# A change to a kernel

A Trainium2 kernel in raw Bass. Each change is traced through the code before it is run; then its result is given, and at the end why.

## The inputs

From the reference program:

~~~python
D_MODEL = 1024
BATCH = 1
SEQ = 256
DEPTH = 2
HEAD_DIM = 64
N_HEADS = D_MODEL // HEAD_DIM
SB_HEADS = N_HEADS // 4
DIL_HEADS = N_HEADS - SB_HEADS
DIL_PATTERNS = ((128, 1), (512, 4), (2048, 16))
DIL_GROUP_HEADS = DIL_HEADS // len(DIL_PATTERNS)
OUT_WIDTH = (SB_HEADS + DIL_GROUP_HEADS) * HEAD_DIM
BLOCK = 128
N_BUCKETS = 32
MAX_DISTANCE = 2048
D_FF = 2816
RWKV_HEAD = 64
RWKV_HEADS = D_MODEL // RWKV_HEAD
D_DECAY_LORA = 64
D_AAA_LORA = 64
D_GATE_LORA = 160
NORM_EPS = 1e-6
GN_EPS = 64e-5
NEG_INF = -1e30
N_EVEN = (DEPTH + 1) // 2
N_ODD = DEPTH // 2
D_PLE = 256
D_POOL = 512
D_CONV = D_MODEL - D_POOL
POOL_WINDOWS = (2, 4, 8, 16)
N_POOL_GROUPS = len(POOL_WINDOWS)
POOL_GROUP_DIM = D_POOL // N_POOL_GROUPS
CONV_WIDTH = 31
D_IN_PROJ = D_POOL + 2 * D_CONV
D_FF_DENSE = 2816
N_EXPERTS = 8
TOP_K = 2
D_FF_EXPERT = 3584
N_DENSE = (DEPTH + 1) // 2
N_MOE = DEPTH // 2
DEEPNORM_ALPHA = (2.0 * DEPTH) ** 0.25
DEEPNORM_BETA = (8.0 * DEPTH) ** -0.25
def setup_inputs(seed=0):
    out = dict(first_inputs(seed))
    for name, value in second_inputs(seed + 1).items():
        if name != "x":
            out[name + "_2"] = value
    return out
def setup_inputs(seed=0):
    import zlib
    import numpy as np
    out = dict(_drawn_inputs(seed))
    spreads = {}
    factors = {'attn_q_norm': 7.901,
     'attn_k_norm': 7.716,
     'rw_w1': 8.0,
     'rw_w2': 8.0,
     'rw_a2': 2.903,
     'rw_kk': 80.579,
     'rw_lnx_b': 8.0,
     'pool_scale_2': 23.347,
     'conv_b_2': 6.582,
     'conv_ln_g_2': 27.573,
     'conv_ln_b_2': 29.994}
    for name, (base, spread) in spreads.items():
        noise = np.random.default_rng([zlib.crc32(name.encode()), seed]).standard_normal(out[name].shape)
        drawn = base * np.exp(spread * noise) if base else spread * noise
        out[name] = __import__('jax').numpy.asarray(drawn.astype(out[name].dtype))
    for name, factor in factors.items():
        out[name] = (out[name] * factor).astype(out[name].dtype)
    return out
~~~

## The kernel

This version passes the check below. Parts that the changes do not touch are left out, as marked.

~~~python
from contextlib import ExitStack
import numpy as np
import concourse.bass as bass
from concourse import mybir
F32 = mybir.dt.float32
F32R = mybir.dt.float32r
ALU = mybir.AluOpType
ACT = mybir.ActivationFunctionType
AX_X = mybir.AxisListType.X
P = 128
D = 1024
T = 256
KT = D // P
# ... lines 14 to 17 left out
CHUNK = 256
UNIT = KT * CHUNK
HEAD = 64
SB_HEADS = 4
DIL_HEADS = 12
DIL_PATTERNS = ((128, 1), (512, 4), (2048, 16))
N_GROUPS = len(DIL_PATTERNS)
GROUP_HEADS = DIL_HEADS // N_GROUPS
N_BUCKETS = 32
MAX_DISTANCE = 2048
NEG_INF = -1e30
SCALE = HEAD ** -0.5
RW_CHUNK = 64
DECAY_SCALE = -float(np.exp(-0.5))
# ... lines 32 to 37 stand in the diff
RAW_SLOTS = 3
MORE_SLOTS = 2
MORE_RAW_AT = 9 * KT * T
HALVES = 4
HALF = UNIT // 2
LEVELS = (2, 4, 8, 16, 32)
N_RW_MASK = 10
PARAMS = [
    ("ffn_norm", 4 * KT), ("mix_norm", 2 * KT), ("rw_mix", 6 * KT), ("rw_w0", KT), ("rw_a0", KT),
    ("rw_kk", KT), ("rw_ka", KT), ("rw_rk", KT), ("rw_lnx_g", KT), ("rw_lnx_b", KT),
    ("attn_q_norm", 1), ("attn_k_norm", 1), ("pool_scale_2", 8), ("conv_w_2", 2 * CONV_WIDTH * 4),
    ("conv_b_2", 8), ("conv_ln_g_2", 8), ("conv_ln_b_2", 8), ("ln1_g_2", 16), ("ln1_b_2", 16),
# ... lines 50 to 56 left out
CONSTS = [
    ("ident", P), ("ones", P), ("head_ones", P), ("later", P), ("eps_rms", 1), ("eps_gn", 1),
    ("eps_ln", 1), ("one", 1), ("iota", N_EXPERTS), ("restart", T),
# ... lines 60 to 66 left out
def constant_arrays():
    row, col = np.arange(P)[:, None], np.arange(P)[None, :]
    c = np.zeros((P, N_CONST), np.float32)
    def put(name, value):
        at = CONST_AT[name]
# ... lines 72 to 83 left out
    before = (row < col).astype(np.float32)
# ... lines 85 to 104 left out
    return {"consts": c, "stick_mask": stick, "dilated_mask": dil, "rwkv_masks": rw,
            "moe_tables": np.concatenate([(row < col).astype(np.float32), np.broadcast_to(col, (P, P)).astype(np.float32)],
# ... lines 107 to 112 left out
def stream_order():
    order = []
    def several(name, first, n, split=True):
        order.extend((name, i, split) for i in range(first, first + n))
    def ffn(gate, up, down, first, n):
        for i in range(n + 1):
            if i < n:
                order.extend([(gate, first + i, True), (up, first + i, True)])
            if i > 0:
                order.append((down, first + i - 1, True))
    n_ffn, n_expert = D_FF // CHUNK, D_FF_EXPERT // CHUNK
    ffn("ffn_w_gate", "ffn_w_up", "ffn_w_down", 0, n_ffn)
    several("attn_w_in", 0, 12)
    several("attn_w_out", 0, 2)
    ffn("ffn_w_gate", "ffn_w_up", "ffn_w_down", n_ffn, n_ffn)
    ffn("ffn_w_gate", "ffn_w_up", "ffn_w_down", 2 * n_ffn, n_ffn)
    for name, n in (("lora_in", 1), ("lora_out", 1), ("rw_wk", 4), ("rw_wr", 4), ("gate_in", 1), ("gate_out", 1),
                    ("rw_wv", 4), ("rw_wo", 4)):
# ... lines 131 to 141 stand in the diff
            for i in range(N_EXPERTS * n_expert + 1):
                if i < N_EXPERTS * n_expert:
                    several("exp_in_2", 2 * i, 2)
                if i > 0:
                    several("exp_w2_2", i - 1, 1)
        several("ple_w_2", layer, 1)
        several("ple_gate_w_2", 4 * layer, 4)
    return order
class Track:
    def __init__(self, semaphore):
        self.semaphore, self.value, self.count, self.counted = semaphore, {}, 0, False
    def step(self, name):
        self.count += 1
        if self.counted:
            assert self.value[name] == self.count, (name, self.value[name], self.count)
        else:
            assert name not in self.value, name
            self.value[name] = self.count
        return self.semaphore, 1
    def at(self, name):
        return self.semaphore, self.value[name] if self.counted else 1
    def recount(self):
        self.count, self.counted = 0, True
class Uncounted:
    def silent(self, *args, **kwargs):
        return self
    matmul = transpose = activation = copy = mul = tensor_tensor = tensor_scalar = tensor_tensor_scan = silent
# ... lines 169 to 176 left out
class Kernel:
    def __init__(self, nc, ctx, dram, out):
# ... lines 179 to 195 left out
        self.source, self.source_scratch = (hi, lo), (hi_scratch, lo_scratch)
# ... lines 197 to 202 left out
        self.std, self.rstd, self.mean = sb("std", T), sb("rstd", T), sb("mean", T)
        self.crowded = sb("crowded", 1, mybir.dt.int32)
        self.bank = [ctx.enter_context(nc.psum_tensor(f"bank{i}", [P, 512], F32)) for i in range(8)]
# ... lines 206 to 208 left out
        self.w_hi_ready, self.w_ready, self.w_read = sem("weights_hi_ready"), sem("weights_ready"), sem("weights_taken")
        self.raw_taken = track("raw_unit_taken")
# ... lines 211 to 214 left out
        self.src_hi, self.src = track("source_hi_ready"), track("source_ready")
        self.all_src_hi, self.all_src = track("all_source_hi_ready"), track("all_source_ready")
        self.x_added, self.x_normed = track("x_added"), track("x_normed")
        self.norm_sums, self.norm_roots, self.normed = track("norm_sums"), track("norm_roots"), track("normed")
# ... lines 219 to 229 left out
        self.mix_mm, self.mix_act = track("mixer_products_done"), track("mixer_scalar_done")
        self.mix_dve, self.mix_pool = track("mixer_vector_done"), track("mixer_gpsimd_done")
# ... lines 232 to 240 left out
        self.unit = {(name, i): n for n, (name, i, _) in enumerate(stream)}
        self.halves = [(n, s) for n, (_, _, split) in enumerate(stream) if split for s in range(2)]
        self.half = {(*stream[n][:2], s): j for j, (n, s) in enumerate(self.halves)}
# ... lines 244 to 250 left out
        self.slot, self.landing, self.before = [], [], []
# ... lines 252 to 267 left out
    def col(self, name, i=0):
        return self.param[:, PARAM_AT[name] + i:PARAM_AT[name] + i + 1]
    def con(self, name):
        at = CONST_AT[name]
        return self.const[:, at:at + dict(CONSTS)[name]]
    def landed(self, n):
        return self.slot_landed[self.slot[n]], self.landing[n]
    def raw_unit(self, name, i, rows=P, cols=UNIT):
        return self.raw_slots[self.slot[self.unit[name, i]]][0:rows, 0:cols]
    def weights(self, j):
        at = slice((j % HALVES) * HALF, (j % HALVES + 1) * HALF)
        return self.w_hi[:, at], self.w_lo[:, at]
    def taken(self, name, i, part=1):
        return self.w_read, self.half[name, i, part] + 1
def blk(tile, k, w=T):
    return tile[:, k * w:(k + 1) * w]
# ... lines 284 to 289 left out
        before = [j for j, (m, _) in enumerate(k.halves) if m < n]
# ... lines 291 to 296 left out
def split_hi(k, name, i, part=None):
    for j in ahead(k, name, i, part, k.hi_done):
        if k.halves[j][1] == 0:
            k.act.wait_ge(*k.landed(k.halves[j][0]))
        if j >= HALVES:
            k.act.wait_ge(k.w_read, j - HALVES + 1)
        k.act.copy(k.weights(j)[0], raw_half(k, j)).then_inc(k.w_hi_ready, 1)
        k.hi_done = j + 1
def split_lo(k, name, i, part=None):
    for j in ahead(k, name, i, part, k.lo_done):
        hi, lo = k.weights(j)
        k.dve.wait_ge(k.w_hi_ready, j + 1)
        k.dve.tensor_tensor(lo, raw_half(k, j), hi.bitcast(F32), ALU.subtract).then_inc(k.w_ready, 1)
        k.lo_done = j + 1
def split_both(split, k, name, i):
    split(k, name, i, 0)
    split(k, name, i, 1)
def mm(k, dst, lhsT, rhs, start, stop, shared=False):
    return k.pe.matmul(dst, lhsT, rhs, start=start, stop=stop, skip_group_check=shared)
def mm3(k, dst, w, at, src, src_at, start, stop, shared, moving_weights=False):
    for i, (a, b) in enumerate(((0, 0), (0, 1), (1, 0))):
        lhsT, rhs = (src[b][:, src_at], w[a][:, at]) if moving_weights else (w[a][:, at], src[b][:, src_at])
        ins = mm(k, dst, lhsT, rhs, start and i == 0, stop and i == 2, shared)
    return ins
def source_hi(k, fill, i, piece, width=T, src_hi=None):
    src_hi = src_hi or k.src_hi
    k.act.copy(blk(k.source[0], i, width), piece).then_inc(*src_hi.step((fill, i)))
def source_lo(k, fill, i, piece, width=T, src_hi=None, src=None):
    src_hi, src = src_hi or k.src_hi, src or k.src
    k.dve.wait_ge(*src_hi.at((fill, i)))
    k.dve.tensor_tensor(blk(k.source[1], i, width), piece, blk(k.source[0], i, width).bitcast(F32),
                        ALU.subtract).then_inc(*src.step((fill, i)))
def squares_scalar(k, f, z, n_k, ready):
    for i in range(n_k):
        ready(i)
        k.act.activation(blk(k.sq, i), blk(z, i), ACT.Square).then_inc(*k.norm_roots.step((f, "square", i)))
def squares_tensor(k, f, bank, n_k):
    for i in range(n_k):
        k.pe.wait_ge(*k.norm_roots.at((f, "square", i)))
        ins = mm(k, k.bank[bank][:, 0:T], k.con("ones"), blk(k.sq, i), i == 0, i == n_k - 1)
    ins.then_inc(*k.norm_sums.step((f, "square")))
def root_scalar(k, f, bank, n, eps):
    k.act.wait_ge(*k.norm_sums.at((f, "square")))
    k.act.activation(k.std[:, :], k.bank[bank][:, 0:T], ACT.Sqrt, bias=k.con(eps),
                     scale=1.0 / n).then_inc(*k.norm_roots.step((f, "std")))
def root_vector(k, f):
    k.dve.wait_ge(*k.norm_roots.at((f, "std")))
    k.dve.reciprocal(k.rstd[:, :], k.std[:, :]).then_inc(*k.normed.step((f, "rstd")))
    k.dve.wait_ge(*k.normed.at((f, "rstd")))
def rms_vector(k, f, gain, first):
    root_vector(k, f)
    for i in range(KT):
        k.dve.scalar_tensor_tensor(blk(k.xn, i), blk(k.x, i), k.col(gain, first + i), k.rstd[:, :], ALU.mult,
                                   ALU.mult).then_inc(*k.normed.step((f, i)))
def centre_tensor(k, f, z, bank, n_k, ready):
    for i in range(n_k):
        ready(i)
        ins = mm(k, k.bank[bank][:, 0:T], k.con("ones"), blk(z, i), i == 0, i == n_k - 1)
    ins.then_inc(*k.norm_sums.step((f, "mean")))
def centre_scalar(k, f, bank, n_k):
    k.act.wait_ge(*k.norm_sums.at((f, "mean")))
    k.act.mul(k.mean[:, :], k.bank[bank][:, 0:T], 1.0 / (n_k * P)).then_inc(*k.norm_roots.step((f, "mean")))
def centre_vector(k, f, z, n_k):
    k.dve.wait_ge(*k.norm_roots.at((f, "mean")))
    for i in range(n_k):
        k.dve.tensor_tensor(blk(z, i), blk(z, i), k.mean[:, :], ALU.subtract).then_inc(*k.normed.step((f, "centred", i)))
def layer_norm_scalar(k, f, z, bank, n_k):
    centre_scalar(k, f, bank, n_k)
    squares_scalar(k, f, z, n_k, lambda i: k.act.wait_ge(*k.normed.at((f, "centred", i))))
    root_scalar(k, f, bank + 1, n_k * P, "eps_ln")
# ... lines 367 to 369 left out
def layer_norm_vector(k, f, z, n_k):
    centre_vector(k, f, z, n_k)
    root_vector(k, f)
def norm_to_x_scalar(k, f, z, gain, bias, layer):
    layer_norm_scalar(k, f, z, 4, KT)
    for i in range(KT):
        k.act.wait_ge(*k.normed.at((f, "scaled", i)))
        k.act.activation(blk(k.x, i), blk(z, i), ACT.Identity, bias=k.col(bias, layer * KT + i),
                         scale=1.0).then_inc(*k.x_normed.step((f, i)))
def norm_to_x_vector(k, f, z, gain, layer):
    layer_norm_vector(k, f, z, KT)
    for i in range(KT):
        k.dve.scalar_tensor_tensor(blk(z, i), blk(z, i), k.col(gain, layer * KT + i), k.rstd[:, :], ALU.mult,
                                   ALU.mult).then_inc(*k.normed.step((f, "scaled", i)))
def split_x_scalar(k, fill, x_ready, f, src_hi=None):
    for i in range(KT):
        k.act.wait_ge(*x_ready.at((f, i)))
        source_hi(k, fill, i, blk(k.x, i), src_hi=src_hi)
def split_x_vector(k, fill, src_hi=None, src=None):
    for i in range(KT):
        source_lo(k, fill, i, blk(k.x, i), src_hi=src_hi, src=src)
def ffn_tensor(k, f, tr, names, first, n, late=False):
    gate_name, up_name, down_name = names
    src = k.all_src if f == "all" else k.src
    for i in range(n):
        banks = [k.bank[4 + 2 * (i % 2)], k.bank[5 + 2 * (i % 2)]]
        for part, name in ((0, gate_name), (1, up_name)):
            for s in range(2):
                j = k.half[name, first + i, s]
                k.pe.wait_ge(k.w_ready, j + 1)
                w = k.weights(j)
                for b in range(2):
                    if part == 0 and s == 0 and i >= 2:
                        k.pe.wait_ge(*tr.hidden.at((f, i - 2, b, "bank")))
                    if part == 0 and s == 0 and i == 1 and b == 1 and late:
                        k.pe.wait_ge(*k.norm_roots.at((f, "std")))
# ... lines 406 to 459 left out
def ffn_vector(k, f, tr, names, first, n, late=False, scale=None):
    gate_name, up_name, down_name = names
    for i in range(n):
# ... lines 463 to 466 left out
        for b in range(2):
            j = 2 * (i % 2) + b
            piece, bank = blk(k.act_buf, j), k.bank[4 + j]
            if late:
                up = blk(k.xn, j)
# ... lines 472 to 514 left out
def half_ffn_scalar(k, which, before):
    f = f"half{which}"
    for i in range(KT):
# ... lines 518 to 522 left out
        k.act.activation(blk(k.source[0], i), blk(k.x, i), ACT.Copy,
                         scale=k.col("ffn_norm", which * KT + i)).then_inc(*k.src_hi.step((f, i)))
# ... lines 525 to 537 left out
def project_tensor(k, name, i, bank, fill=None, tokens_first=False):
    for s in range(2):
        jh = k.half[name, i, s]
# ... lines 541 to 563 left out
class AttentionTiles:
    def __init__(self, k):
        A = KT * T
        self.Q, self.K, self.V = k.arena[:, 0:A], k.arena[:, A:2 * A], k.arena[:, 2 * A:3 * A]
        at = 3 * A
# ... lines 569 to 579 left out
    def unit(self, i):
# ... lines 581 to 593 left out
        project_tensor(k, "attn_w_in", i, 4 + i % 2, "attn" if i == 0 else None, i == 2 or i >= 9)
# ... lines 595 to 634 left out
        row_product_tensor(k, "attn_w_out", u, k.source, 2 * u,
                           lambda s: k.pe.wait_ge(*k.src.at(("merged", 2 * u + s))), u == 0, u == 1)
def stick_scores_tensor(k, a, h):
    rows, block, bank = slice(HEAD * (h % 2), HEAD * (h % 2) + HEAD), h // 2, k.bank[h]
# ... lines 639 to 643 left out
    bank, soft = k.bank[h], a.slot[h][:, N_LOGIT:2 * N_LOGIT]
# ... lines 645 to 650 left out
    rows, bank, wt = slice(HEAD * (h % 2), HEAD * (h % 2) + HEAD), k.bank[h], a.slot[h][:, 3 * N_LOGIT:4 * N_LOGIT]
# ... lines 652 to 668 left out
        ins = mm(k, k.bank[2 * slot + g // per_bank][:, a0:a0 + n_keys],
                 a.Q[rows, block * T + tt * P:block * T + (tt + 1) * P], a.K[rows, block * T:block * T + n_keys], True, True)
# ... lines 671 to 674 left out
def attention_scalar(k):
# ... lines 676 to 681 left out
    for i in range(12):
# ... lines 683 to 715 left out
        for u in NORM_AFTER.get(i, ()):
# ... lines 717 to 719 left out
            k.act.activation(a.norm_tiles(u)[0], k.bank[6 + u % 2][:, :], ACT.Sqrt, bias=k.con("eps_rms"),
                             scale=1.0 / HEAD).then_inc(*k.at_act.step(("root", u)))
# ... lines 722 to 749 left out
def attention_vector(k):
# ... lines 751 to 755 left out
    for i in range(12):
# ... lines 757 to 778 left out
                k.dve.tensor_tensor(wt, wt, a.smask, ALU.mult).then_inc(*k.at_dve.step(("weights", h)))
        for u in NORM_AFTER.get(i, ()):
            s_s, s_r = a.norm_tiles(u)
            unit = a.unit(u)
# ... lines 783 to 833 left out
        ins = k.pool.tensor_tensor(a.bias[:, j * w3:(j + 1) * w3], a.bias[:, j * w3:(j + 1) * w3], a.dmask, ALU.add)
# ... lines 835 to 840 left out
class RwkvTiles:
    def __init__(self, k):
        A = KT * T
# ... lines 844 to 848 left out
        at = 9 * A + 4 * T
# ... lines 850 to 869 left out
    bank = k.bank[4 + q % 4]
    for j in range(2):
        for kt in range(KT):
# ... lines 873 to 880 left out
        ins = mm(k, k.bank[u][:, j * T:(j + 1) * T], k.con("head_ones"), blk(src, 2 * u + j), True, True)
# ... lines 882 to 902 left out
        for kt in range(KT):
# ... lines 904 to 921 left out
        rwkv_project_tensor(k, "rw_wk", u, q, 2, t.xm[0])
# ... lines 923 to 926 left out
        rwkv_project_tensor(k, "rw_wr", u, q, 0, t.xm[1])
# ... lines 928 to 947 left out
            rwkv_project_tensor(k, "rw_wv", u, q, 3, t.xm[1])
# ... lines 949 to 955 left out
    for kt in range(0, KT, PAIRS):
# ... lines 957 to 968 left out
        for kt in blocks:
# ... lines 970 to 1002 left out
        k.act.activation(unit_of(t.grow, u), unit_of(t.cum, u), ACT.Exp, scale=DECAY_SCALE)
        k.act.activation(unit_of(t.ld, u), unit_of(t.ld, u), ACT.Exp, scale=DECAY_SCALE)
        k.act.activation(unit_of(t.cum, u), unit_of(t.cum, u), ACT.Exp, scale=-DECAY_SCALE)\
# ... lines 1006 to 1025 left out
    for kt in range(0, KT, PAIRS):
# ... lines 1027 to 1042 left out
        for kt in range(KT):
# ... lines 1044 to 1080 left out
        dve.tensor_tensor(kk, kk, inv, ALU.mult).then_inc(*ve.step(("unit", u)))
# ... lines 1082 to 1105 left out
    for kt in range(0, KT, PAIRS):
# ... lines 1107 to 1123 left out
    for kt in range(0, KT, PAIRS):
# ... lines 1125 to 1145 left out
        at = 4 * N_MAT * C
# ... lines 1147 to 1153 left out
        self.S = [t.states[:, (slot * 4 + i) * HEAD:(slot * 4 + i + 1) * HEAD] for i in range(4)]
# ... lines 1155 to 1158 left out
        self.masks, self.kt = t.masks, kt
# ... lines 1160 to 1167 left out
def pair_tensor(k, t, kt, slot):
# ... lines 1169 to 1175 left out
        for i, src in enumerate((z.bt, z.kt_)):
# ... lines 1177 to 1194 left out
    for li, size in enumerate(LEVELS):
# ... lines 1196 to 1209 left out
        elif 1 < li < 4:
            dst, src = (("BH", z.bt), ("KH", z.kt_))[li - 2]
# ... lines 1212 to 1276 left out
def pair_scalar(k, t, kt, slot):
# ... lines 1278 to 1284 left out
    for li, size in enumerate(LEVELS):
        act.wait_ge(*p.at((kt, "x", li)))
        act.copy(half_columns(z.X[li], size, 0), dense(b0[:, 0:N_MAT * C // 2], size)).then_inc(*a.step((kt, "X", li)))
        if 0 < li < 4:
            name, dst = (("Xs", z.Xs), ("BH", z.BH), ("KH", z.KH))[li - 1]
            act.wait_ge(*p.at((kt, name)))
            act.copy(dst, b1[:, 0:T]).then_inc(*a.step((kt, name)))
        yield
        yield
    for n in range(4):
# ... lines 1295 to 1298 left out
        act.copy(z.U[part(c), s * P:(s + 1) * P], b1[part(c), 0:P]).then_inc(*a.step((kt, "U", n)))
        yield
        if n == 0:
            act.wait_ge(*p.at((kt, "S", 1)))
            act.copy(z.S[1], b0[:, 0:HEAD]).then_inc(*a.step((kt, "S", 1)))
        if n == 3:
            act.wait_ge(*p.at((kt, "y_states")))
            act.copy(z.y, b0[:, 0:T]).then_inc(*a.step((kt, "y")))
        yield
    yield
    act.wait_ge(*d.at((kt, "centred")))
# ... lines 1310 to 1312 left out
    act.activation(z.y2, b0[:, 0:T], ACT.Sqrt, bias=k.con("eps_gn"), scale=1.0 / HEAD).then_inc(*a.step((kt, "std")))
    yield
def pair_vector(k, t, kt, slot):
# ... lines 1316 to 1322 left out
        half = 2 * N_MAT * C
# ... lines 1324 to 1330 left out
        for to, at, mask in ((z.Ti, 0, 8), (z.TiT, P, 2)):
# ... lines 1332 to 1334 left out
    dve.tensor_tensor(mats(z.Ti), mats(z.Ti), z.mask(9), ALU.add).then_inc(*d.step((kt, "t", -1)))
    dve.tensor_tensor(mats(z.TiT), mats(z.TiT), z.mask(9), ALU.add).then_inc(*d.step((kt, "TiT")))
    yield
    earlier = finish_vector(k, t, kt - PAIRS, slot) if kt >= PAIRS else None
    for li, size in enumerate(LEVELS):
# ... lines 1340 to 1348 left out
        dve.tensor_tensor(piece, piece, dense(b1[:, 0:N_MAT * C // 2], size), ALU.add).then_inc(*d.step((kt, "tt", li)))
# ... lines 1350 to 1376 left out
        ins = dve.tensor_tensor(piece, z.b[c][:, 0:P].rearrange("p (s t) -> p s t", s=TT), piece, ALU.add)
# ... lines 1378 to 1380 left out
    chained(dve.scalar_tensor_tensor(z.y, b0[:, 0:T], -1.0 / HEAD, z.y, ALU.mult, ALU.add), "centred")
    yield
    if kt >= KT - PAIRS:
        for _ in finish_vector(k, t, kt, slot):
            pass
def finish_vector(k, t, kt, slot):
    z = PairTiles(k, t, kt, slot)
    dve, a, d = k.dve, k.pair_act[slot], k.pair_fin[slot]
    dve.wait_ge(*a.at((kt, "std")))
# ... lines 1390 to 1392 left out
    dve.scalar_tensor_tensor(z.y, z.y, k.col("rw_lnx_g", kt), z.y2, ALU.mult, ALU.mult).then_inc(*d.step((kt, "y_scaled")))
# ... lines 1394 to 1421 left out
TE_TAPS = 13
VP, UP = T + PAD_CONV, T + PAD_POOL
def tap_matrix(k, i):
    at = ARENA - 4 * TE_TAPS * P
    return k.arena[:, at + i * P:at + (i + 1) * P]
def taps_gpsimd(k, layer):
    for i in range(4 * TE_TAPS):
        g, j = i // TE_TAPS, i % TE_TAPS
        ins = k.pool.tensor_scalar(tap_matrix(k, i), k.con("ident"), k.col("conv_w_2", (layer * CONV_WIDTH + j) * 4 + g),
                                   None, ALU.mult)
    ins.then_inc(*k.mix_pool.step((layer, "taps")))
class MixerTiles:
    def __init__(self, k):
        at = 0
        for name, n in (("up", 4 * UP), ("s_a", 4 * UP), ("s_b", 4 * UP), ("vp", 4 * VP), ("val", 4 * T), ("y", 4 * T),
                        ("cat", KT * T), ("inv", 4 * T), ("dd", 4 * T), ("z", KT * T), ("gate", 4 * T)):
            tile = k.arena[:, at:at + n]
            at += n
            if name in ("up", "s_a", "s_b", "vp", "inv", "dd"):
                tile = tile.rearrange("p (g t) -> p g t", g=4)
            if name == "up":
                self.up = tile
            elif name == "s_a":
                self.s_a = tile
            elif name == "s_b":
                self.s_b = tile
            elif name == "vp":
                self.vp = tile
            elif name == "val":
                self.val = tile
            elif name == "y":
                self.y = tile
            elif name == "cat":
                self.cat = tile
            elif name == "inv":
                self.inv = tile
            elif name == "dd":
                self.dd = tile
            elif name == "z":
                self.z = tile
# ... lines 1462 to 1476 stand in the diff
        for j in range(TE_TAPS):
# ... lines 1478 to 1501 stand in the diff
        for c in range(4):
            for k2 in range(2):
                kt = 2 * half + k2
                if c == 0:
                    k.pe.wait_ge(*k.src.at((f, kt)))
                at = k2 * 512 + c * P
# ... lines 1508 to 1530 stand in the diff
        k.act.wait_ge(*k.x_added.at((("ple", 0), KT - 1)))
    k.act.dma_start(t.inv.rearrange("p g t -> p (g t)"), k.dram["inverse_count"]).then_inc(k.inverse_landed, 16)
# ... lines 1533 to 1622 stand in the diff
    k.dve.tensor_tensor(blk(k.source[1], at, 2 * T), piece, blk(k.source[0], at, 2 * T).bitcast(F32), ALU.subtract)\
        .then_inc(*k.src.step((fill, i)))
def mixer_gpsimd(k, layer):
    t = MixerTiles(k)
    if layer == 0:
        k.pool.wait_ge(*k.x_added.at(("rwkv", KT - 1)))
        taps_gpsimd(k, 0)
    else:
        k.pool.wait_ge(*k.x_added.at((("ple", 0), KT - 1)))
    for tile in (t.up, t.s_a, t.s_b):
# ... lines 1633 to 1639 stand in the diff
        k.pool.tensor_tensor(dst[:, i:4, PAD_POOL:UP], cur[:, i:4, PAD_POOL:UP],
                             cur[:, i:4, PAD_POOL - w // 2:UP - w // 2], ALU.add)\
            .then_inc(*k.mix_pool.step((layer, "sum", i)))
        k.pool.wait_ge(*k.mix_pool.at((layer, "sum", i)))
        cur = dst
    k.pool.wait_ge(k.inverse_landed, 16 * (layer + 1))
    for i in range(4):
        ins = k.pool.tensor_tensor(t.dd[:, i, :], t.sums[i][:, i, PAD_POOL:UP], t.inv[:, i, :], ALU.mult)
    ins.then_inc(*k.mix_pool.step((layer, "means")))
    k.pool.wait_ge(*k.mix_pool.at((layer, "means")))
    k.pool.tensor_tensor(t.dd, t.dd, t.up[:, :, PAD_POOL:UP], ALU.subtract).then_inc(*k.mix_pool.step((layer, "dd")))
# ... lines 1651 to 1656 left out
def per_layer_tensor(k, layer):
    row_product_tensor(k, "ple_w_2", layer, k.hidden, 0, lambda s: k.pe.wait_ge(*k.src.at((("p", layer), s))), True, True)
    for u in range(4):
        project_tensor(k, "ple_gate_w_2", 4 * layer + u, 4 + u, ("ln2", layer) if u == 0 else None)
def per_layer_scalar(k, layer):
    A = KT * T
    pT, gate = k.arena[:, 0:2 * T], k.arena[:, A:2 * A]
    k.act.dma_start(pT, k.dram["p_2"][layer]).then_inc(k.p_landed, 16)
    k.act.wait_ge(k.p_landed, 16 * (layer + 1))
    for i in range(2):
        k.act.copy(blk(k.hidden[0], i), blk(pT, i)).then_inc(*k.src_hi.step((("p", layer), i)))
    split_both(split_hi, k, "ple_w_2", layer)
    for u in range(4):
        split_both(split_hi, k, "ple_gate_w_2", 4 * layer + u)
        k.act.wait_ge(*k.taken("ple_gate_w_2", 4 * layer + u))
        k.act.activation(gate[:, 2 * u * T:(2 * u + 2) * T], k.bank[4 + u][:, :], ACT.Sigmoid)\
            .then_inc(*k.ple_act.step((layer, u)))
def per_layer_vector(k, layer):
    A = KT * T
    pT, gate, prod = k.arena[:, 0:2 * T], k.arena[:, A:2 * A], k.arena[:, 2 * A:3 * A]
    for i in range(2):
        k.dve.wait_ge(*k.src_hi.at((("p", layer), i)))
        k.dve.tensor_tensor(blk(k.hidden[1], i), blk(pT, i), blk(k.hidden[0], i).bitcast(F32), ALU.subtract)\
            .then_inc(*k.src.step((("p", layer), i)))
# ... lines 1681 to 1691 left out
class MoeTiles:
    def __init__(self, k):
        A = KT * T
# ... lines 1695 to 1698 left out
        self.earlier, self.ramp = k.arena[:, 6 * A:6 * A + P], k.arena[:, 6 * A + P:6 * A + 2 * P]
# ... lines 1700 to 1707 left out
def route_tensor(k):
    t = MoeTiles(k)
    at = PARAM_AT["router_w_2"]
    for tt in range(TT):
        for kt in range(KT):
# ... lines 1713 to 1718 left out
    ones, bank = k.con("ones"), k.bank[7]
# ... lines 1720 to 1725 left out
    mm(k, bank[:, 2 * E:3 * E], ones, second, False, True).then_inc(*k.route_mm.step("places"))
    k.pe.wait_ge(*k.route_dve.at("crowded"))
def route_scalar(k):
    t = MoeTiles(k)
    A = KT * T
# ... lines 1731 to 1739 left out
def route_vector(k, tile_limit):
# ... lines 1741 to 1743 left out
    for tt in range(TT):
# ... lines 1745 to 1759 left out
        k.dve.tensor_tensor(dif, m2, m1, ALU.subtract).then_inc(*k.route_dve.step(("difference", tt)))
# ... lines 1761 to 1786 left out
    before = k.hi_done, k.lo_done
# ... lines 1788 to 1795 left out
    after = k.hi_done, k.lo_done
# ... lines 1797 to 1800 left out
def all_products_tensor(k, i):
    tr = k.all
    banks = [k.bank[4 + 2 * (i % 2)], k.bank[5 + 2 * (i % 2)]]
    for q in range(4):
        j = k.half[EXPERT_IN, 2 * i + q // 2, q % 2]
        k.pe.wait_ge(k.w_ready, j + 1)
# ... lines 1807 to 1819 left out
        ins.then_inc(k.w_read, 1)
# ... lines 1821 to 1823 left out
        ins = k.pe.transpose(k.bank[6][0:E, tt * P:(tt + 1) * P], t.gates[:, tt * E:(tt + 1) * E], k.con("ident"))
# ... lines 1825 to 1839 left out
def all_scalar(k):
    t = MoeTiles(k)
    k.act.wait_ge(*k.spread_mm.at("turned"))
    k.act.copy(t.gT, k.bank[6][0:E, 0:T]).then_inc(*k.spread_act.step("turned"))
    for e in range(0, E, 2):
        k.act.wait_ge(*k.spread_mm.at(e))
        k.act.copy(t.wide[:, e * T:(e + 2) * T], k.bank[4 + e // 2 % 2][:, :]).then_inc(*k.spread_act.step(e))
# ... lines 1847 to 1849 left out
    for i in range(n):
        for u in (2 * i, 2 * i + 1):
            split_both(split_hi, k, EXPERT_IN, u)
        for b in range(2):
            j = 2 * (i % 2) + b
            piece = blk(k.act_buf, j)
            k.act.wait_ge(*(tr.products.at(("all", i)) if b == 0 else k.taken(EXPERT_IN, 2 * i + 1)))
# ... lines 1857 to 1860 left out
            if i >= 2:
                k.act.wait_ge(*k.taken(EXPERT_DOWN, i - 2))
            k.act.copy(blk(k.hidden[0], j), piece).then_inc(*tr.gates.step(("all", i, b, "hi")))
# ... lines 1864 to 1909 left out
        for half in range(2):
# ... lines 1911 to 1917 left out
        bank = spare_bank(sc.at(("back", e)))
# ... lines 1919 to 1923 left out
        bank = k.bank[4 + n % 2]
# ... lines 1925 to 1937 left out
        bank = spare_bank(ve.at(("hidden", n)))
# ... lines 1939 to 1966 left out
        for half in range(2):
# ... lines 1968 to 1991 left out
def own_scalar(k):
# ... lines 1993 to 1995 left out
    def gather(e, spare):
        q = e % 2
        for half in range(2):
            spare += 1
            k.act.wait_ge(*mt.at(("gathered", e, half)))
            if e >= 2:
                k.act.wait_ge(*k.taken(EXPERT_IN, 2 * (e - 1) * EXPERT_UNITS - 1))
# ... lines 2003 to 2006 left out
        k.act.copy(t.back[q], k.bank[6 + spare % 2][:, 0:T]).then_inc(*sc.step(("back", e)))
        return spare
    def turn(n, spare):
        spare += 1
        k.act.wait_ge(*mt.at(("turned", n)))
        if n >= 2:
            k.act.wait_ge(*k.taken(EXPERT_DOWN, n - 2))
        k.act.copy(blk(k.hidden[0], n % 2), k.bank[6 + spare % 2][:, 0:T]).then_inc(*sc.step(("hidden", n)))
        return spare
    def down(n):
        e, i = divmod(n, EXPERT_UNITS)
        split_both(split_hi, k, EXPERT_DOWN, n)
        if i == EXPERT_UNITS - 1:
            k.act.wait_ge(*k.taken(EXPERT_DOWN, n))
# ... lines 2021 to 2026 left out
        for half in range(2):
# ... lines 2028 to 2033 left out
    for n in range(last + 1):
# ... lines 2035 to 2039 left out
        k.act.wait_ge(*k.taken(EXPERT_IN, 2 * n + 1))
# ... lines 2041 to 2051 left out
def own_vector(k):
# ... lines 2053 to 2055 left out
    def gather(e, spare):
        q = e % 2
        if e >= 2:
            k.dve.wait_ge(*k.taken(EXPERT_IN, 2 * (e - 1) * EXPERT_UNITS - 1))
# ... lines 2060 to 2065 left out
        for half in range(2):
# ... lines 2067 to 2073 left out
    def turn(n, spare):
        spare += 1
        k.dve.wait_ge(*sc.at(("hidden", n)))
        k.dve.tensor_tensor(blk(k.hidden[1], n % 2), k.bank[6 + spare % 2][:, 0:T],
                            blk(k.hidden[0], n % 2).bitcast(F32), ALU.subtract).then_inc(*ve.step(("hidden", n)))
        return spare
    def scatter(e, spare):
        for u in range(4):
# ... lines 2082 to 2085 left out
            k.dve.tensor_tensor(piece, piece, k.bank[6 + spare % 2][:, :], ALU.add).then_inc(*ve.step(("z", e, u)))
        return spare
    k.dve.wait_ge(*k.x_normed.at((("ln1", 1), KT - 1)))
    k.dve.tensor_scalar(t.z, k.x[:, :], ALPHA, None, ALU.mult).then_inc(*ve.step("z"))
# ... lines 2090 to 2112 left out
def tensor_program(k):
# ... lines 2114 to 2121 left out
    ln_to_x_tensor(k, ("ln1", 0), z, lambda c: k.pe.wait_ge(*k.mix_dve.at((0, "z", c))))
# ... lines 2123 to 2126 left out
    ln_to_x_tensor(k, ("ln1", 1), z, lambda c: k.pe.wait_ge(*k.mix_dve.at((1, "z", c))))
# ... lines 2128 to 2131 left out
        for half in range(2):
# ... lines 2133 to 2140 left out
def scalar_program(k):
# ... lines 2142 to 2163 left out
    for q in range(2 * TT):
        k.act.wait_ge(*k.store_mm.at(q))
        k.act.copy(nat[:, q * 512:(q + 1) * 512], k.bank[4 + q][:, :]).then_inc(*k.store_act.step(q))
# ... lines 2167 to 2199 left out
def sync_program(k):
    for n, (name, i, _) in enumerate(k.stream):
        if k.before[n] is not None:
            before_name, before_i, split = k.stream[k.before[n]]
            if split:
                k.sp.wait_ge(k.w_ready, k.half[before_name, before_i, 1] + 1)
            else:
                k.sp.wait_ge(*k.raw_taken.at((before_name, before_i)))
        elif n == 1:
            k.sp.wait_ge(k.x_landed, 32)
        elif n == k.first_wide:
            k.sp.wait_ge(*k.mix_mm.at((1, "taps", 3)))
        src = k.dram[name][i]
        rows, cols = src.shape
        k.sp.dma_start(k.raw_slots[k.slot[n]][0:rows, 0:cols], src).then_inc(k.slot_landed[k.slot[n]], 16)
# ... lines 2215 to 2224 left out
def column_units(w):
    w = np.asarray(w)
    w = w.reshape(-1, KT, P, w.shape[-1] // CHUNK, CHUNK)
    return np.ascontiguousarray(w.transpose(0, 3, 2, 1, 4)).reshape(-1, P, UNIT)
def side_by_side(a, b):
    w = np.stack([column_units(a), column_units(b)], axis=1).reshape(-1, 2, P, KT, CHUNK)
    return np.ascontiguousarray(w.reshape(-1, 2, P, 2, KT // 2, CHUNK).transpose(0, 3, 2, 4, 1, 5)).reshape(-1, P, UNIT)
# ... lines 2232 to 2237 left out
def lay_out(inp):
    d = dict(constant_arrays())
    d["x"] = token_T(inp["x"].reshape(T, D))
    d["p_2"] = np.stack([token_T(inp["p_2"][i].reshape(T, -1)) for i in range(2)])
    cols = []
    for name, n in PARAMS:
        a = np.asarray(inp[name])
        if name in ("attn_q_norm", "attn_k_norm"):
            c = np.concatenate([a.reshape(HEAD, 1)] * 2, axis=0)
        elif name == "router_w_2":
            c = a.reshape(KT, P, N_EXPERTS).transpose(1, 0, 2).reshape(P, -1)
        else:
# ... lines 2250 to 2260 stand in the diff
    d["lora_out"] = np.concatenate([inp["rw_w2"][0], inp["rw_a2"][0]], axis=1)[None]
    g1 = np.asarray(inp["rw_g1"][0])
    d["gate_in"] = column_units(np.pad(g1, ((0, 0), (0, CHUNK - g1.shape[1]))))
    g2 = np.asarray(inp["rw_g2"][0])
    d["gate_out"] = row_units(np.pad(g2, ((0, CHUNK - g2.shape[0]), (0, 0))))
    d["pool_w_2"] = np.ascontiguousarray(np.asarray(inp["pool_w_2"]).transpose(0, 2, 1, 3)).reshape(2, P, 4 * P)
    d["conv_pw_2"] = np.ascontiguousarray(
        np.asarray(inp["conv_pw_2"]).reshape(2, 4, P, 512).transpose(0, 2, 1, 3)).reshape(2, P, UNIT)
    bucket = bucket_of_distance()
    table = np.asarray(inp["rel_bias"])
# ... lines 2271 to 2279 left out
def kernel(**inputs):
# ... lines 2281 to 2284 left out
    dram = {name: nc.dram_tensor(f"in_{name}", a.shape, mybir.dt.from_np(a.dtype), kind="ExternalInput").ap()
# ... lines 2286 to 2290 left out
~~~

## The check

Each version is built for the chip and then run in the instruction-level simulator with its race detector on. The run must end, and the outputs must be finite and agree with the reference within bounds. A version can fail by a data race, a semaphore race, a deadlock, NaN or inf, wrong values, a read of memory that it has not written, or a refusal by the build. The simulator fills memory that was never written with NaN and refuses most reads of bytes that still belong to an earlier tile.

## Change 1, to the kernel above

~~~diff
--- before.py
+++ after.py
@@ -32,6 +32,7 @@
 CONV_WIDTH = 31
 PAD_CONV = CONV_WIDTH - 1
 POOL_WINDOWS = (2, 4, 8, 16)
+IN_ORDER = (0, 1, 2, 4, 3, 5)
 PAD_POOL = 16
 ALPHA = 4.0 ** 0.25
 ARENA = 23296
@@ -131,11 +132,12 @@
         several(name, 0, n, False)
     ffn("ffn_w_gate", "ffn_w_up", "ffn_w_down", 3 * n_ffn, n_ffn)
     for layer in range(2):
-        several("w_in_2", 6 * layer + 2, 4)
-        several("w_in_2", 6 * layer, 2)
+        for u in IN_ORDER:
+            several("w_in_2", 6 * layer + u, 1)
         several("pool_w_2", layer, 1, False)
+        several("w_out_2", 4 * layer, 2)
         several("conv_pw_2", layer, 1)
-        several("w_out_2", 4 * layer, 4)
+        several("w_out_2", 4 * layer + 2, 2)
         if layer == 0:
             ffn("dense_w1_2", "dense_w3_2", "dense_w2_2", 0, n_ffn)
         else:
@@ -1462,15 +1464,20 @@
             else:
                 self.gate = tile
         self.sums = {0: self.s_a, 1: self.s_b, 2: self.s_a, 3: self.s_b}
-IN_ORDER = (2, 3, 4, 5, 0, 1)
 def mixer_tensor(k, layer):
     t = MixerTiles(k)
+    f = ("conv", layer)
     for q, u in enumerate(IN_ORDER):
         if q >= 4:
             k.pe.wait_ge(*k.mix_act.at((layer, "in", q - 4)))
         project_tensor(k, "w_in_2", 6 * layer + u, 4 + q % 4, ("mix", layer) if q == 0 else None)
+    w = k.raw_unit("pool_w_2", layer, P, 4 * P)
+    k.pe.wait_ge(*k.landed(k.unit["pool_w_2", layer]))
+    k.pe.wait_ge(*k.mix_pool.at((layer, "dd")))
+    for g in range(4):
+        ins = mm(k, k.bank[g][:, 0:T], w[:, g * P:(g + 1) * P], t.dd[:, g, :], True, True)
+        ins.then_inc(*(k.mix_mm.step((layer, "pool", g)) if g < 3 else k.raw_taken.step(("pool_w_2", layer))))
     k.pe.wait_ge(*k.mix_pool.at((layer, "taps")))
-    k.pe.wait_ge(*k.mix_pool.at((layer, "zeroed")))
     k.pe.wait_ge(*k.mix_act.at((layer, "in", 3)))
     for g in range(4):
         k.pe.wait_ge(*k.mix_dve.at((layer, "v", g)))
@@ -1478,24 +1485,12 @@
             ins = mm(k, k.bank[6 + g // 2][:, (g % 2) * T:(g % 2 + 1) * T], tap_matrix(k, g * TE_TAPS + j),
                      t.vp[:, g, j:j + T], j == 0, j == TE_TAPS - 1)
         ins.then_inc(*k.mix_mm.step((layer, "taps", g)))
-    n = k.unit["pool_w_2", layer]
-    w = k.raw_unit("pool_w_2", layer, P, 4 * P)
-    k.pe.wait_ge(*k.landed(n))
-    k.pe.wait_ge(*k.mix_pool.at((layer, "dd")))
-    for u in range(2):
-        k.pe.wait_ge(*k.mix_act.at((layer, "in", 4 + u)))
-        for j in range(2):
-            g = 2 * u + j
-            ins = mm(k, k.bank[4 + u][:, j * T:(j + 1) * T], w[:, g * P:(g + 1) * P], t.dd[:, g, :], True, True)
-        ins.then_inc(*(k.mix_mm.step((layer, "pool", 0)) if u == 0 else k.raw_taken.step(("pool_w_2", layer))))
-    f = ("conv", layer)
-    for i in range(4):
-        if i == 0:
-            k.pe.wait_ge(*k.src.at((("pool", layer), 3)))
-        k.pe.wait_ge(*k.mix_dve.at((layer, "y", i)))
-        ins = mm(k, k.bank[4][:, 0:T], k.con("ones"), blk(t.y, i), i == 0, i == 3)
-    ins.then_inc(*k.norm_sums.step((f, "mean")))
+    mixer_out_tensor(k, layer, 0, 0, ("pool", layer))
+    centre_tensor(k, f, t.y, 4, 4, lambda g: k.pe.wait_ge(*k.mix_dve.at((layer, "y", g))))
+    mixer_out_tensor(k, layer, 0, 1, ("pool", layer))
     squares_tensor(k, f, 5, 4)
+    for s in range(2):
+        mixer_out_tensor(k, layer, 1, s, ("pool", layer))
     for half in range(2):
         j = k.half["conv_pw_2", layer, half]
         k.pe.wait_ge(k.w_ready, j + 1)
@@ -1508,23 +1503,19 @@
                 ins = mm3(k, k.bank[6 + c // 2][:, (c % 2) * T:(c % 2 + 1) * T], k.weights(j), slice(at, at + P),
                           k.source, slice((4 + kt) * T, (5 + kt) * T), kt == 0 and c % 2 == 0, kt == 3, True)
         ins.then_inc(k.w_read, 1)
-    for u in range(4):
-        if u >= 2:
-            k.pe.wait_ge(*k.src.at((("point", layer), u - 2)))
-        else:
-            k.pe.wait_ge(*k.norm_roots.at((f, "std")))
+    for v in (2, 3):
         for s in range(2):
-            jh = k.half["w_out_2", 4 * layer + u, s]
-            k.pe.wait_ge(k.w_ready, jh + 1)
-            if u == 0 and s == 1:
-                k.pe.wait_ge(*k.src.at((("point", layer), 1)))
-            for j in range(2):
-                for k4 in range(KT // 2):
-                    kt = s * KT // 2 + k4
-                    ins = mm3(k, k.bank[4 + u][:, j * T:(j + 1) * T], k.weights(jh),
-                              slice(k4 * CHUNK + j * P, k4 * CHUNK + (j + 1) * P), k.source,
-                              slice(kt * T, (kt + 1) * T), kt == 0 and j == 0, kt == KT - 1, True)
-            ins.then_inc(k.w_read, 1)
+            mixer_out_tensor(k, layer, v, s, ("point", layer))
+def mixer_out_tensor(k, layer, v, s, fill):
+    j, kt = k.half["w_out_2", 4 * layer + v, s], 2 * v + s
+    k.pe.wait_ge(k.w_ready, j + 1)
+    k.pe.wait_ge(*k.src.at((fill, kt if v < 2 else kt // 2 - 2)))
+    for c in range(KT):
+        ins = mm3(k, k.bank[c // 2][:, (c % 2) * T:(c % 2 + 1) * T], k.weights(j), slice(c * P, (c + 1) * P),
+                  k.source, slice(kt * T, (kt + 1) * T), kt == 0 and c % 2 == 0, kt == KT - 1, True)
+        if kt == KT - 1 and c % 2 and c < KT - 1:
+            ins.then_inc(*k.mix_mm.step((layer, "out", c // 2)))
+    ins.then_inc(k.w_read, 1)
 def mixer_scalar(k, layer):
     t = MixerTiles(k)
     if layer == 1:
@@ -1533,90 +1524,112 @@
     split_x_scalar(k, ("mix", layer), k.x_added, "half3" if layer == 0 else ("ple", 0))
     for q, u in enumerate(IN_ORDER):
         split_both(split_hi, k, "w_in_2", 6 * layer + u)
-        bank = k.bank[4 + q % 4]
+        bank, two = k.bank[4 + q % 4], slice(2 * (u % 2) * T, 2 * (u % 2) * T + 2 * T)
         k.act.wait_ge(*k.taken("w_in_2", 6 * layer + u))
-        if q < 2:
-            ins = k.act.copy(t.val[:, 2 * q * T:(2 * q + 2) * T], bank[:, :])
-        elif q < 4:
-            ins = k.act.activation(t.gate[:, 2 * (q - 2) * T:(2 * (q - 2) + 2) * T], bank[:, :], ACT.Sigmoid)
+        if u < 2:
+            k.act.wait_ge(*k.mix_pool.at((layer, "zeroed")))
+            ins = k.act.copy(t.up[:, 2 * u:2 * u + 2, PAD_POOL:UP], bank[:, :].rearrange("p (g t) -> p g t", g=2))
+        elif u < 4:
+            ins = k.act.copy(t.val[:, two], bank[:, :])
         else:
-            k.act.wait_ge(*k.mix_pool.at((layer, "zeroed")))
-            ins = k.act.copy(t.up[:, 2 * (q - 4):2 * (q - 4) + 2, PAD_POOL:UP],
-                             bank[:, :].rearrange("p (g t) -> p g t", g=2))
+            ins = k.act.activation(t.gate[:, two], bank[:, :], ACT.Sigmoid)
         ins.then_inc(*k.mix_act.step((layer, "in", q)))
     split_hi(k, "pool_w_2", layer)
-    for u in range(2):
-        k.act.wait_ge(*(k.mix_mm.at((layer, "pool", 0)) if u == 0 else k.raw_taken.at(("pool_w_2", layer))))
-        for j in range(2):
-            g = 2 * u + j
-            k.act.activation(blk(t.cat, g), k.bank[4 + u][:, j * T:(j + 1) * T], ACT.Copy,
-                             scale=k.col("pool_scale_2", layer * 4 + g)).then_inc(*k.mix_act.step((layer, "cat", g)))
-            k.act.wait_ge(*k.mix_act.at((layer, "cat", g)))
-            source_hi(k, ("pool", layer), g, blk(t.cat, g))
+    for g in range(4):
+        k.act.wait_ge(*(k.mix_mm.at((layer, "pool", g)) if g < 3 else k.raw_taken.at(("pool_w_2", layer))))
+        k.act.activation(blk(k.source[0], g), k.bank[g][:, 0:T], ACT.Copy, scale=k.col("pool_scale_2", layer * 4 + g))\
+            .then_inc(*k.src_hi.step((("pool", layer), g)))
     f = ("conv", layer)
-    layer_norm_scalar(k, f, t.y, 4, 4)
+    split_hi(k, "w_out_2", 4 * layer, 0)
+    centre_scalar(k, f, 4, 4)
+    squares_scalar(k, f, t.y, 4, lambda i: k.act.wait_ge(*k.normed.at((f, "centred", i))))
+    split_hi(k, "w_out_2", 4 * layer, 1)
+    root_scalar(k, f, 5, 4 * P, "eps_ln")
+    split_hi(k, "w_out_2", 4 * layer + 1, 0)
     for g in range(4):
         k.act.wait_ge(*k.mix_dve.at((layer, "scaled", g)))
         k.act.activation(blk(t.y, g), blk(t.y, g), ACT.Silu, bias=k.col("conv_ln_b_2", layer * 4 + g), scale=1.0)\
             .then_inc(*k.mix_act.step((layer, "silu", g)))
         k.act.wait_ge(*k.mix_act.at((layer, "silu", g)))
         k.act.copy(blk(k.source[0], 4 + g), blk(t.y, g)).then_inc(*k.src_hi.step((f, g)))
+    split_hi(k, "w_out_2", 4 * layer + 1, 1)
     split_both(split_hi, k, "conv_pw_2", layer)
     k.act.wait_ge(*k.taken("conv_pw_2", layer))
     for u in range(2):
         k.act.copy(blk(k.source[0], 2 + u, 2 * T), k.bank[6 + u][:, :]).then_inc(*k.src_hi.step((("point", layer), u)))
-    for u in range(4):
-        split_both(split_hi, k, "w_out_2", 4 * layer + u)
+    for v in (2, 3):
+        split_both(split_hi, k, "w_out_2", 4 * layer + v)
     norm_to_x_scalar(k, ("ln1", layer), t.z, "ln1_g_2", "ln1_b_2", layer)
+def taps_vector(k, t, layer):
+    for pair in ((0, 1), (2, 3)):
+        for j in range(TE_TAPS, CONV_WIDTH):
+            for g in pair:
+                y, tap = blk(t.y, g), t.vp[:, g, j:j + T]
+                w = k.col("conv_w_2", (layer * CONV_WIDTH + j) * 4 + g)
+                if j == TE_TAPS:
+                    k.dve.wait_ge(*k.mix_dve.at((layer, "v", g)))
+                    ins = k.dve.tensor_scalar(y, tap, w, k.col("conv_b_2", layer * 4 + g), ALU.mult, ALU.add)
+                else:
+                    k.dve.wait_ge(*k.mix_dve.at((layer, "tap", g, j - 1)))
+                    ins = k.dve.scalar_tensor_tensor(y, tap, w, y, ALU.mult, ALU.add)
+                ins.then_inc(*k.mix_dve.step((layer, "tap", g, j)))
+                yield
+def some(steps, n):
+    for _ in range(n):
+        next(steps, None)
 def mixer_vector(k, layer):
     t = MixerTiles(k)
     split_x_vector(k, ("mix", layer))
     k.dve.wait_ge(*k.mix_pool.at((layer, "zeroed")))
+    taps = taps_vector(k, t, layer)
     for q, u in enumerate(IN_ORDER):
-        split_both(split_lo, k, "w_in_2", 6 * layer + u)
-        if q in (2, 3):
+        split_lo(k, "w_in_2", 6 * layer + u, 0)
+        some(taps, 8 if q > 3 else 0)
+        split_lo(k, "w_in_2", 6 * layer + u, 1)
+        some(taps, 8 if q == 4 else 0)
+        if u >= 4:
             k.dve.wait_ge(*k.mix_act.at((layer, "in", q)))
-            for j in range(2):
-                g = 2 * (q - 2) + j
+            for g in (2 * (u - 4), 2 * (u - 4) + 1):
                 k.dve.tensor_tensor(t.vp[:, g, PAD_CONV:VP], blk(t.val, g), blk(t.gate, g), ALU.mult)\
                     .then_inc(*k.mix_dve.step((layer, "v", g)))
-    k.dve.wait_ge(*k.mix_dve.at((layer, "v", 3)))
-    for g in range(4):
-        y = blk(t.y, g)
-        for j in range(TE_TAPS, CONV_WIDTH):
-            w, tap = k.col("conv_w_2", (layer * CONV_WIDTH + j) * 4 + g), t.vp[:, g, j:j + T]
-            if j == TE_TAPS:
-                ins = k.dve.tensor_scalar(y, tap, w, k.col("conv_b_2", layer * 4 + g), ALU.mult, ALU.add)
-            else:
-                ins = k.dve.scalar_tensor_tensor(y, tap, w, y, ALU.mult, ALU.add)
-            ins.then_inc(*k.mix_dve.step((layer, "tap", g, j)))
-            k.dve.wait_ge(*k.mix_dve.at((layer, "tap", g, j)))
-        k.dve.wait_ge(*k.mix_mm.at((layer, "taps", g // 2 * 2 + 1)))
-        k.dve.tensor_tensor(y, y, k.bank[6 + g // 2][:, (g % 2) * T:(g % 2 + 1) * T], ALU.add)\
-            .then_inc(*k.mix_dve.step((layer, "y", g)))
+    some(taps, 2 * (CONV_WIDTH - TE_TAPS) - 24)
     split_lo(k, "pool_w_2", layer)
     for g in range(4):
-        source_lo(k, ("pool", layer), g, blk(t.cat, g))
+        k.dve.wait_ge(*k.src_hi.at((("pool", layer), g)))
+        k.dve.scalar_tensor_tensor(blk(k.source[1], g), k.bank[g][:, 0:T], k.col("pool_scale_2", layer * 4 + g),
+                                   blk(k.source[0], g).bitcast(F32), ALU.mult, ALU.subtract)\
+            .then_inc(*k.src.step((("pool", layer), g)))
+    some(taps, 2 * (CONV_WIDTH - TE_TAPS))
+    split_lo(k, "w_out_2", 4 * layer, 0)
+    for g in range(4):
+        k.dve.wait_ge(*k.mix_mm.at((layer, "taps", g // 2 * 2 + 1)))
+        k.dve.wait_ge(*k.mix_dve.at((layer, "tap", g, CONV_WIDTH - 1)))
+        k.dve.tensor_tensor(blk(t.y, g), blk(t.y, g), k.bank[6 + g // 2][:, (g % 2) * T:(g % 2 + 1) * T], ALU.add)\
+            .then_inc(*k.mix_dve.step((layer, "y", g)))
     f = ("conv", layer)
     k.dve.wait_ge(*k.mix_dve.at((layer, "y", 3)))
-    layer_norm_vector(k, f, t.y, 4)
+    centre_vector(k, f, t.y, 4)
+    split_lo(k, "w_out_2", 4 * layer, 1)
+    root_vector(k, f)
     for g in range(4):
         k.dve.scalar_tensor_tensor(blk(t.y, g), blk(t.y, g), k.col("conv_ln_g_2", layer * 4 + g), k.rstd[:, :], ALU.mult,
                                    ALU.mult).then_inc(*k.mix_dve.step((layer, "scaled", g)))
+    split_lo(k, "w_out_2", 4 * layer + 1, 0)
     for g in range(4):
         k.dve.wait_ge(*k.src_hi.at((f, g)))
         k.dve.tensor_tensor(blk(k.source[1], 4 + g), blk(t.y, g), blk(k.source[0], 4 + g).bitcast(F32), ALU.subtract)\
             .then_inc(*k.src.step((f, g)))
+    split_lo(k, "w_out_2", 4 * layer + 1, 1)
     split_both(split_lo, k, "conv_pw_2", layer)
     for u in range(2):
         source_lo_wide(k, ("point", layer), u, 2 + u, k.bank[6 + u][:, :])
-    for u in range(4):
-        split_both(split_lo, k, "w_out_2", 4 * layer + u)
-        k.dve.wait_ge(*k.taken("w_out_2", 4 * layer + u))
-        for j in range(2):
-            c = 2 * u + j
-            k.dve.scalar_tensor_tensor(blk(t.z, c), blk(k.x, c), ALPHA, k.bank[4 + u][:, j * T:(j + 1) * T], ALU.mult,
-                                       ALU.add).then_inc(*k.mix_dve.step((layer, "z", c)))
+    for v in (2, 3):
+        split_both(split_lo, k, "w_out_2", 4 * layer + v)
+    for c in range(KT):
+        if c % 2 == 0:
+            k.dve.wait_ge(*(k.mix_mm.at((layer, "out", c // 2)) if c < KT - 2 else k.taken("w_out_2", 4 * layer + 3)))
+        k.dve.scalar_tensor_tensor(blk(t.z, c), blk(k.x, c), ALPHA, k.bank[c // 2][:, (c % 2) * T:(c % 2 + 1) * T],
+                                   ALU.mult, ALU.add).then_inc(*k.mix_dve.step((layer, "z", c)))
     norm_to_x_vector(k, ("ln1", layer), t.z, "ln1_g_2", layer)
 def source_lo_wide(k, fill, i, at, piece):
     k.dve.wait_ge(*k.src_hi.at((fill, i)))
@@ -1633,7 +1646,7 @@
         k.pool.memset(tile[:, :, 0:PAD_POOL], 0.0)
     k.pool.memset(t.vp[:, :, 0:PAD_CONV], 0.0).then_inc(*k.mix_pool.step((layer, "zeroed")))
     k.pool.wait_ge(*k.mix_pool.at((layer, "zeroed")))
-    k.pool.wait_ge(*k.mix_act.at((layer, "in", 5)))
+    k.pool.wait_ge(*k.mix_act.at((layer, "in", 1)))
     cur = t.up
     for i, w in enumerate(POOL_WINDOWS):
         dst = t.sums[i]
@@ -2250,11 +2263,11 @@
             c = a.reshape(n, P).T
         cols.append(c)
     d["params"] = np.ascontiguousarray(np.concatenate(cols, axis=1))
-    for name in ("ffn_w_gate", "ffn_w_up", "attn_w_in", "rw_wr", "rw_wk", "rw_wv", "rw_wo", "w_in_2", "w_out_2",
+    for name in ("ffn_w_gate", "ffn_w_up", "attn_w_in", "rw_wr", "rw_wk", "rw_wv", "rw_wo", "w_in_2",
                  "dense_w1_2", "dense_w3_2", "ple_gate_w_2"):
         d[name] = column_units(inp[name])
     d["exp_in_2"] = side_by_side(inp["exp_w1_2"], inp["exp_w3_2"])
-    for name in ("ffn_w_down", "attn_w_out", "dense_w2_2", "exp_w2_2", "ple_w_2"):
+    for name in ("ffn_w_down", "attn_w_out", "dense_w2_2", "exp_w2_2", "ple_w_2", "w_out_2"):
         d[name] = row_units(inp[name])
     k_tiles = lambda w: np.asarray(w).reshape(KT, P, -1).transpose(1, 0, 2).reshape(P, -1)
     d["lora_in"] = np.concatenate([k_tiles(inp["rw_w1"]), k_tiles(inp["rw_a1"])], axis=1)[None]
~~~

### Trace

1. Hunks in order.
 - `IN_ORDER` becomes (0,1,2,4,3,5) and moves to the top.
 - The stream loads w_in in that order, then pool_w, w_out units 0 and 1, conv_pw, w_out 2 and 3.
 - `mixer_tensor`: pool products move before the taps, to banks 0..3. The waits on `zeroed`, `("in", 4 + u)` and `src (("pool", layer), 3)` go. w_out is accumulated by row units in banks 0..3 through `mixer_out_tensor`.
 - `mixer_scalar`: `up` comes first, `cat` is dropped, hi goes straight into `source[0]`, and the w_out splits are spread out.
 - `mixer_vector`: taps come from a generator, pool lo is computed from PSUM, and z is read from banks 0..3.
 - Pool waits on `("in", 1)`.
 - `lay_out`: w_out_2 moves to `row_units`.

2. Input projections. q=0,1 give u=0,1 (banks 4,5, `up`). q=2 is u=2 (bank 6, val 0:2T) and q=3 is u=4 (bank 7, gate 0:2T). q=4 is u=3 (bank 4, val 2T:4T) and q=5 is u=5 (bank 5, gate 2T:4T). Reuse of banks 4 and 5 waits on `("in", q - 4)`. `v` 0,1 at q=3 needs val from q=2; `v` 2,3 at q=5 needs val from q=4. DVE's wait on `("in", q)` covers both through the cumulative count. The stream order matches.

3. Is `up` complete before the GpSimd sums? u=0 and u=1 finish at in 0 and in 1, and ACT waits on `zeroed` before writing the interior. `("in", 1)` is therefore the right count. The PE's lost `zeroed` wait is covered by `(layer, "dd")`, which is later on the same track, and GpSimd itself waited on `zeroed`. Closed.

4. Taps generator. The first pair has 18 × 2 = 36 steps: q=4 takes 8+8, q=5 takes 8, and the rest is 36 − 24 = 12. The second pair takes 36. Each step waits on its own `j - 1`; the first waits on `v`. The last window is j=30, 30:286, which equals VP. `y` is added only after tap 30 and the PE taps of both halves of the bank. Closed by `k.mix_mm.at((layer, "taps", g // 2 * 2 + 1))`.

5. Pool result into source. ACT writes `source[0]` after `taken` of the last w_in unit, so the w_in reads are over. DVE takes bank g × scale − hi: one PSUM input, one SBUF tensor and a pointer scalar, which the Trainium skill's PSUM page allows (at most one tensor input from PSUM). ACT and DVE share bank g only in sequence, through `src_hi`.

6. Layout. A row unit of 2048 columns holds two k-tiles of 1024. Half s of unit v is kt = 2v+s, and `slice(c * P, (c + 1) * P)` picks output block c within HALF = 1024. attn_w_out (512 rows, two units, source index 2u) fits the same form. `row_units` itself is left out.

7. Accumulation flags. At kt=0, c=0 starts bank 0 and clears its bits; c=1 finds bits clear and overwrites; c=2 starts bank 1. Later kt add. conv_pw, mean and squares use banks 4..7, so no start falls into 0..3 midway. kt=7 marks c=1,3,5 on `mix_mm` and c=7 on `w_read`; DVE waits on exactly these. Sums are right.

8. Deadlock? Let J be the first w_out half. PE takes J, mean, J+1, squares, J+2, J+3, then conv_pw. ACT places J before `centre_scalar`, J+1 after the squares, J+2 after the root, J+3 after silu. DVE places them after taps, centring, scaling and source lo. conv_pw J+4 waits for `w_read` J+1, which is the product before the mean. No cycle among the printed calls.

9. Banks 0..3 between the pool reads and the first w_out product. Pool group g fills bank g; ACT reads it for hi, then DVE reads it for lo and steps `src (("pool", layer), g)`. The first call is `mixer_out_tensor(k, layer, 0, 0, ("pool", layer))`, so kt=0, and its waits are `w_ready` J+1 and `src (("pool", layer), 0)`. It then writes every bank: c=0,1 bank 0, c=2,3 bank 1, c=4,5 bank 2, c=6,7 bank 3. The src wait proves only that bank 0 has been read. What protects bank 1 from the start at c=2 while ACT or DVE still reads pool group 1?

10. The only other candidate is `w_ready` J+1. If the low split of J is issued at the printed `split_lo(k, "w_out_2", 4 * layer, 0)`, it stands behind all four pool reads on the FIFO DVE queue and would close the hole. But `split_lo` loops over `ahead(k, name, i, part, k.lo_done)` and keeps a `lo_done` mark, and `split_lo(k, "pool_w_2", layer)` is called for a unit with no halves of its own. With every w_in half already split explicitly, that call has work only if `ahead` runs past the named unit. It stands before the pool reads. The four weight slots allow J there, since J needs only w_in half J−4 consumed. The body of `ahead` is mostly left out, so the distance is not shown. Its name, the marks and this call point to splitting J before the pool reads.

11. In that case, do the PE's earlier waits help? The taps wait on `taps`, `("in", 3)` and `v` g; none follows pool groups 1..3. The `y` waits come with the mean, after the first w_out product. The removed `src (("pool", layer), 3)` wait was the one that covered all groups. The PE taps take long enough that the clash may never occur in time, but no semaphore orders it. The PSUM page says a PE write and an engine read in one bank and quadrant collide, so semaphores must guard by bank.

12. Remaining places. Mean in bank 4 and squares in bank 5 follow `y`, which follows `v` 3 and so in 5: closed. conv_pw over tap banks 6,7 follows all `y` adds through `centred`. Point hi over blocks 4..7 waits on `taken("conv_pw_2", layer)`. z reads of bank c//2 run while PE is on later banks. `first_wide` is set in lines left out; the taps it waits for still precede every w_out product of layer 1.

13. Weighing: arithmetic, layout and progress hold. The riskiest access is the first w_out product over banks 1..3, ordered by a wait for group 0 alone plus a weight count that a running-ahead split would meet too early. The forecast is a data race on those PSUM banks. A pass remains possible if the hidden `ahead` stops at the named half.

Verdict before the run: it fails with a data race (chance of passing: 45 in 100).

### Result

The version failed with a data race.

~~~text
PsumBankConflict: PSUM bank conflict (core 0): PE WRITE(bank1) and the earlier DVE READ(bank1) both use PSUM bank 1, partitions 0-31, and nothing orders them: the earlier instruction is DVE instruction #1294 and engine PE is only synchronized with DVE instructions through #1293.
Prior Instruction I-47744 : DVE TensorScalarPtr wait:S[source_hi_ready]>=54 out=[dt.float32r@source_lo_set+256:[[2048, 128], [1, 256]]] in=[dt.float32@bank1_set:[[512, 128], [1, 256]], dt.float32@params_set+155:[[562, 128], [1, 1]], dt.float32@source_hi_set+256:[[2048, 128], [1, 256]]] op0=AluOpType.mult reverse0=False op1=AluOpType.subtract reverse1=False apply_transpose=False is_tensor_scalar_addr=False is_scalar_tensor_tensor=True is_tensor_tensor_scan=False negate_second_output=False  update:S[source_ready]++1
Current Instruction I-10729 :  PE Matmult out=[dt.float32@bank1_set:[[512, 128], [1, 256]]] in=[dt.float32r@source_hi_set:[[2048, 128], [1, 256]], dt.float32r@weights_hi_set+256:[[4096, 128], [1, 128]]] start_tensor_calc=True stop_tensor_calc=False tile_size=(128, 128) tile_position=(0, 0) 
~~~

## Trying a fix

Steps 9 to 11 found it. DVE #1294 is the pool group 1 read, with output at `source_lo` +256; PE is synchronized only through #1293, likely group 0. A repair must order all four reads before the first w_out product; one wait on group 3 does.

~~~diff
--- before.py
+++ after.py
@@ -1486,4 +1486,5 @@
                      t.vp[:, g, j:j + T], j == 0, j == TE_TAPS - 1)
         ins.then_inc(*k.mix_mm.step((layer, "taps", g)))
+    k.pe.wait_ge(*k.src.at(("pool", layer), 3)) if False else k.pe.wait_ge(*k.src.at((("pool", layer), 3)))
     mixer_out_tensor(k, layer, 0, 0, ("pool", layer))
     centre_tensor(k, f, t.y, 4, 4, lambda g: k.pe.wait_ge(*k.mix_dve.at((layer, "y", g))))
~~~

The DVE steps group 3 after its reads of all four banks, and each read follows the ACT read through `src_hi`, so both readers of banks 0 to 3 are ordered before the first product. No pool read needs a w_out product, so the wait closes no cycle among printed calls. The later waits on groups 0 to 3 stay valid. The remaining risk is a second fault hidden behind the first, such as a left-out part of `ahead` or `row_units`. Chance of passing: 86 in 100.

The patched version passed the check.

The run confirms that the wait closes this fault; nothing was run on a chip. The patch is a cure. The half of its line before `if False else` never executes. "Must order all four reads before the first w_out product" is stricter than needed: bank g's reads need only precede c=2g. What is given up is the overlap of the products in banks 0 to 2 with later pool reads.

## Why change 1 failed

The rule is in the message and on the Trainium skill's PSUM page: a TensorE write and a VectorE read in one bank and quadrant must be ordered by a semaphore. Before the change the pool products lay in banks 4 and 5, only ACT read them, and PE waited for `src` of `(("pool", layer), 3)` before the mean overwrote bank 4. Without that order a chip could meet a collision or overwrite an unread product (not run).

The trace in hindsight. The forecast was right. Step 9 decided it: "The src wait proves only that bank 0 has been read". Step 10 rested on the left-out body of `ahead`; "through #1293" settles that `w_ready` gave no later cover. Step 11's "the clash may never occur in time" was a guess. PE's wait on group 0's step can release it just as DVE turns to group 1, with six matmuls (c=0 and c=1, three each) before bank 1. Step 8's order of splits followed the printed calls; the result shows that the first half's low split came earlier than its own call. Recounted, the tap counts (36, 24, 12) and the J−4 slot reuse hold, and the patched version's pass bears out step 13 on arithmetic, layout and progress.

To carry over. When one loop's products move to several PSUM banks and the next writer touches all of them, check, for each bank, that a wait ahead of the first write to it covers that bank's readers, and do not credit a weight-ready count whose split may be issued ahead of those reads.
